# A change to a kernel

A Trainium2 kernel in Tile. Each change is traced through the code before it is run; then its result is given, and at the end why.

## The inputs

From the reference program:

~~~python
D_MODEL = 1024
BATCH = 1
SEQ = 128
DEPTH = 2
DEC_BATCH = 1
DEC_SEQ = 256
PAST_LEN = 128
GRID_W = 64
Q_BLOCK = 128
ROPE_BASE = 10000.0
EPS = 1e-6
A_HEADS = 4
A_KV_HEADS = 2
A_HEAD_DIM = 64
B_HEADS = 4
B_KEY_DIM = 32
B_VAL_DIM = 64
B_GATE_RANK = 16
B_GATE_NORM = 16.0
B_CHUNK = 64
C_HEADS = 4
C_HEAD_DIM = 32
D_HEADS = 4
D_NOPE_DIM = 64
D_ROPE_DIM = 32
D_V_DIM = 64
D_Q_RANK = 192
D_KV_RANK = 128
N_BRANCH = 4
BRANCH_WIDTH = 256
D_FF = 2816
CONV_W = 3
kernel_name = 'hybrid_diffusion_prefix_trunk_step'
~~~

The reference program's inputs, by name, type and shape:

~~~text
x_prompt: float32 [1, 128, 1024]
x_sample: float32 [1, 256, 1024]
c: float32 [1, 1024]
cache_a_k: float32 [1, 2, 128, 2, 64]
cache_a_v: float32 [1, 2, 128, 2, 64]
state_b_fwd: float32 [1, 2, 4, 32, 64]
state_b_bwd: float32 [1, 2, 4, 32, 64]
cache_c_k: float32 [1, 2, 128, 4, 2, 32]
cache_c_v: float32 [1, 2, 128, 4, 64]
cache_d_ckv: float32 [1, 2, 128, 128]
cache_d_krope: float32 [1, 2, 128, 32]
c_ctx: float32 [1024]
w_mod: float32 [2, 1024, 6144]
b_mod: float32 [2, 6144]
norm1_g: float32 [2, 1024]
norm2_g: float32 [2, 1024]
w_in: float32 [2, 1024, 6528]
a_qnorm_g: float32 [2, 64]
a_knorm_g: float32 [2, 64]
b_gate_w_fwd: float32 [2, 16, 128]
b_gate_b_fwd: float32 [2, 128]
b_gate_w_bwd: float32 [2, 16, 128]
b_gate_b_bwd: float32 [2, 128]
b_onorm_g: float32 [2, 64]
c_lq1: float32 [2, 32]
c_lk1: float32 [2, 32]
c_lq2: float32 [2, 32]
c_lk2: float32 [2, 32]
c_onorm_g: float32 [2, 64]
d_qnorm_g: float32 [2, 192]
d_w_uq: float32 [2, 192, 384]
d_kvnorm_g: float32 [2, 128]
d_w_ukv: float32 [2, 128, 512]
w_branch: float32 [2, 4, 256, 1024]
w_out: float32 [2, 1024, 1024]
w_ffu: float32 [2, 1024, 2816]
w_ffg: float32 [2, 1024, 2816]
conv_w: float32 [2, 3, 2816]
conv_b: float32 [2, 2816]
w_ffd: float32 [2, 2816, 1024]
final_g: float32 [1024]
~~~

## The kernel

This version passes the check below. Parts that the changes do not touch are left out, as marked.

~~~python
import math
from collections import deque
import numpy as np
import concourse.bass as bass
from concourse import mybir
from concourse._compat import with_exitstack
F32 = mybir.dt.float32
F32R = mybir.dt.float32r
I32 = mybir.dt.int32
U8 = mybir.dt.uint8
AF = mybir.ActivationFunctionType
ALU = mybir.AluOpType
AX = mybir.AxisListType
PSUM = bass.MemoryType.PSUM
L = 2
NT = 384
EPS = 1e-6
NF = 22
FD = (8, 7, 7)
SEG = ((0, 128), (128, 384))
CS0 = dict(ident=(0, 128), ones=(128, 128), sel=(256, 2), cvec=(258, 16))
NCS0 = 274
CST = dict(trif=(0, 128), trib=(128, 128), bd=(256, 256), cos_a=(512, 128), sin_a=(640, 128), cos_c=(768, 64),
           sin_c=(832, 64), eye2=(896, 32))
NCST = 928
VEC = dict(n1=(0, 8), n2=(8, 8), bmod=(16, 96), cw=(112, 66), cb=(178, 22), fg=(200, 8))
NVEC = 208
GAN = dict(ga=(0, 128), gb=(128, 64), gc=(192, 64), gdq=(256, 192), gdk=(448, 128), lqk=(576, 128), avc=(704, 128))
NGAN = 832
PKD = dict(uq0=(0, 384), uq1=(384, 384), ukv=(768, 512))
PKE = dict(sf=(0, 256), sb=(256, 256), gw=(512, 256))
NPKD, NPKE = 1280, 768
NMSK = 128 + 5 * 32
FK = 3
NU = NT + 2
RC = (0.6127977038364543, -2.043313830363309, 1.8766171890415242)
BACKLOG = 2500.0
class Clock:
    def __init__(self):
        self.t = dict(P=0.0, V=0.0, S=0.0, G=0.0)
        self.ready, self.touch, self.slots = {}, {}, {}
        self.mark = 0.0
# ... lines 43 to 58 left out
    def note(self, eng, fn, args, kw):
        aps = [(k, v) for k, v in list(enumerate(args)) + list(kw.items()) if isinstance(v, bass.AP)]
        if not aps:
            return
# ... lines 63 to 82 left out
    def __init__(self, clk, key, eng):
        self.clk, self.key, self.eng = clk, key, eng
    def __getattr__(self, fn):
        f = getattr(self.eng, fn)
        def go(*args, **kw):
            self.clk.note(self.key, fn, args, kw)
            return f(*args, **kw)
        return go
class Chain:
    def __init__(self, clk):
        self.clk, self.q, self.ready, self.cond = clk, deque(), 0.0, None
    def can(self):
        t = self.clk.t
        return (bool(self.q) and (self.cond is None or self.cond()) and self.ready <= t["P"]
                and max(t["V"], t["S"]) <= t["P"] + BACKLOG)
    def step(self, done):
        name, gen = self.q[0]
        self.clk.mark = 0.0
        try:
            self.cond = next(gen)
        except StopIteration:
            self.cond = None
            done.add(name)
            self.q.popleft()
        self.ready = self.clk.mark
@with_exitstack
def trunk_kernel(es, tc, a, o):
    nc = tc.nc
    clk = Clock()
    V, S, G, PE = (Engine(clk, k, e) for k, e in zip("VSGP", (nc.vector, nc.scalar, nc.gpsimd, nc.tensor)))
    prog, units = [], []
    def plan(us, fn):
        units.extend(us)
        prog.append(fn)
    cp = es.enter_context(tc.tile_pool(name="cp", bufs=1))
    wp = es.enter_context(tc.tile_pool(name="wp", bufs=1))
    ps = es.enter_context(tc.tile_pool(name="ps", bufs=1, space=PSUM))
    wk = es.enter_context(tc.tile_pool(name="wk", bufs=1))
    dp = es.enter_context(tc.tile_pool(name="dp", bufs=1, space=bass.MemoryType.DRAM))
    def T(pool, shape, tag, dt=F32, bufs=1):
        return pool.tile(shape, dt, tag=tag, name=tag, bufs=bufs)
    NB = dict(d=3, m=4, x=1)
    live = {k: [] for k in NB}
    held = set()
    def ptile(tag, hold=False):
        t = ps.tile([128, 512], F32, tag=tag, name=tag, bufs=NB[tag])
        lv = live[tag]
        if len(lv) >= NB[tag]:
            free = [n for n in lv if n not in held] or lv
            old = min(free, key=lambda n: clk.touch.get(n, 0.0))
            lv.remove(old)
            clk.slots[t.name] = clk.touch.get(old, 0.0)
        lv.append(t.name)
        if hold:
            held.add(t.name)
        return t
    def dtile():
        return ptile("d")
    def mtile(hold=False):
        return ptile("m", hold)
    def drop(t):
        held.discard(t.name)
    cs0 = T(cp, [128, NCS0], "cs0")
    cst = T(cp, [128, NCST], "cst")
    msk = T(cp, [128, NMSK], "msk", U8)
    uu = [(T(cp, [128, NU], f"hh{k}", F32R), T(cp, [128, NU], f"hl{k}", F32R)) for k in range(8)]
    hh = [u[:, :NT] for u, _ in uu]
    hl = [u[:, :NT] for _, u in uu]
    hx = [(hh[k], hl[k]) for k in range(8)]
    sums = T(cp, [128, NT], "sums")
    vec = [T(cp, [128, NVEC], f"vec{l}") for l in range(L)]
    modT = [T(cp, [128, 48, 2], f"mod{l}") for l in range(L)]
    cact = T(cp, [128, 8, 32], "cact")
    xd = T(dp, [128, 8 * NT], "xd")
    def view(t, lay, name):
        s, n = lay[name]
        return t[:, s:s + n]
    def C(name):
        return view(cs0, CS0, name) if name in CS0 else view(cst, CST, name)
    def VV(l, name):
        return view(vec[l], VEC, name)
    ident = C("ident")
    xs = [None] * 8
    def xtile(k):
        xs[k] = T(cp, [128, NT], "xs", bufs=8)
        return xs[k]
    RB, HB, AHEAD = 3, 3, 2
    raw, wh, wl = {}, {}, {}
    st = dict(dma=0, conv=0, use=0)
    def issue_dma():
        i = st["dma"]
        src, n = units[i]
        t = T(wp, [128, 1280], "raw", bufs=RB)
        nc.sync.dma_start(t[:, :n], src)
        raw[i] = t
        st["dma"] += 1
    def prefetch():
        while st["dma"] < len(units) and len(raw) < RB:
            issue_dma()
    def issue_conv():
        i = st["conv"]
        n = units[i][1]
        prefetch()
        h = T(wp, [128, 1280], "wh", F32R, bufs=HB)
        lo = T(wp, [128, 1280], "wl", F32R, bufs=HB)
        S.copy(h[:, :n], raw[i][:, :n])
        sub(lo[:, :n], raw[i][:, :n], h[:, :n].bitcast(F32))
        wh[i], wl[i] = h, lo
        raw.pop(i)
        st["conv"] += 1
        prefetch()
    def getw(ahead=AHEAD):
        i = st["use"]
        st["use"] += 1
        while st["conv"] <= min(i + ahead, len(units) - 1):
            issue_conv()
        return wh.pop(i), wl.pop(i)
    def mul(out, x, y):
        V.tensor_tensor(out, x, y, op=ALU.mult)
    def add(out, x, y):
        V.tensor_tensor(out, x, y, op=ALU.add)
    def sub(out, x, y):
        V.tensor_tensor(out, x, y, op=ALU.subtract)
    def mm(out, lhsT, rhs, start, stop):
        PE.matmul(out, lhsT=lhsT, rhs=rhs, start=start, stop=stop)
    def fm(out, w, col, xv, first=True, last=True):
        h, lo = w
        n = len(xv)
        for i, (xh, xl) in enumerate(xv):
            c = slice(col + 128 * i, col + 128 * i + 128)
            mm(out, h[:, c], xh, first and i == 0, False)
            mm(out, lo[:, c], xh, False, False)
            mm(out, h[:, c], xl, False, last and i == n - 1)
            if i % 3 == 2 and i < n - 1:
                yield
    def tmaj(out, w, col, n, k, t, start, stop):
        h, lo = w
        tk = slice(128 * t, 128 * t + 128)
        mm(out, hh[k][:, tk], h[:, col:col + n], start, False)
        mm(out, hl[k][:, tk], h[:, col:col + n], False, False)
        mm(out, hh[k][:, tk], lo[:, col:col + n], False, stop)
    def rsqrt(y, x, t, u):
        def prod(f, c):
            if f is None:
                V.tensor_scalar(u, x, c, None, op0=ALU.mult)
            elif t.free_size() <= 4:
                for i in range(t.free_size()):
                    V.scalar_tensor_tensor(t[:, i], y[:, i], u[:, i], y[:, i], op0=ALU.mult, op1=ALU.mult)
            else:
                mul(t, y, y)
                mul(t, t, u)
        V.tensor_scalar(t.bitcast(I32), x.bitcast(I32), 1, None, op0=ALU.logical_shift_right)
        prod(None, RC[0])
        V.tensor_scalar(y.bitcast(I32), t.bitcast(I32), -1.0, float(0x5F3759DF), op0=ALU.mult, op1=ALU.add)
        prod(y, None)
        V.scalar_tensor_tensor(t, t, RC[1], t, op0=ALU.add, op1=ALU.mult)
        prod(None, -0.5)
        V.scalar_tensor_tensor(y, t, RC[2], y, op0=ALU.add, op1=ALU.mult)
        prod(y, None)
        V.scalar_tensor_tensor(y, t, 1.5, y, op0=ALU.add, op1=ALU.mult)
    cm = {"fin": deque()}
    chains = [Chain(clk), Chain(clk)]
    done = set()
    def pump():
        for c in chains:
            if c.can():
                c.step(done)
    def finish(name):
        while name not in done:
            tgt = next(c for c in chains if any(n == name for n, _ in c.q))
            for c in chains:
                if c is not tgt and c.can():
                    c.step(done)
            assert tgt.cond is None or tgt.cond()
            tgt.step(done)
    def dense(gen):
        for _ in gen:
            pump()
    def split(h, lo, src):
        S.copy(h, src)
        sub(lo, src, h.bitcast(F32))
    def mod_setup():
        cv = C("cvec").rearrange("p (k m) -> p k m", k=8)
        th = T(wk, [128, 8, 2], "th0")
        V.memset(cact, 0.0)
        S.activation(th, cv, AF.Tanh, scale=0.5)
        V.scalar_tensor_tensor(th, th, 1.0, cv, op0=ALU.add, op1=ALU.mult)
        V.tensor_scalar(cact[:, :, 0:2], th, 0.5, None, op0=ALU.mult)
    def mod_fix(l, g, c0, c1):
        d = modT[l][:, 8 * g + c0:8 * g + c1]
        if g in (1, 4):
            n = VV(l, "n1" if g == 1 else "n2")[:, c0:c1].unsqueeze(2).to_broadcast([128, c1 - c0, 2])
            V.scalar_tensor_tensor(d, d, 1.0, n, op0=ALU.add, op1=ALU.mult)
        if g == 2:
            V.tensor_scalar(d, d, 0.5, None, op0=ALU.mult)
    def mod_stream(l, groups, slots):
        box, todo = {}, [(g, k) for g in groups for k in range(8)]
        def load():
            n = len(box.setdefault("q", [])) + box.get("n", 0)
            if n < len(todo):
                g, k = todo[n]
                t = slots(n)
                nc.sync.dma_start(t, a["wmod"][l, 128 * k:128 * k + 128, 1024 * g:1024 * g + 1024])
                box["q"].append(t)
        def pre(depth):
            for _ in range(depth):
                load()
            return iter(())
        def part(g, k):
            if k == 0:
                box["p"] = ptile("x")
            w = box["q"].pop(0)
            box["n"] = box.get("n", 0) + 1
            for c in range(4):
                mm(box["p"][32 * c:32 * c + 32, :256], cact[:, k], w[:, 256 * c:256 * c + 256], k == 0, k == 7)
            load()
            if k == 7:
                box["sb"] = T(wk, [128, 256], "modsb")
                V.tensor_copy(box["sb"], box["p"][:, :256])
            return iter(())
        def turn(g):
            q = ptile("x")
            for i in range(2):
                PE.transpose(q[:, 128 * i:128 * i + 128], box["sb"][:, 128 * i:128 * i + 128], ident)
            src = q[:, :256].rearrange("p (q c m) -> p c q m", q=2, c=4)[:, :, :, 0:2]
            bm = VV(l, "bmod").rearrange("p (g c q m) -> p g c q m", g=6, c=4, q=2)[:, g]
            add(modT[l][:, 8 * g:8 * g + 8].rearrange("p (c q) m -> p c q m", c=4), src, bm)
            mod_fix(l, g, 0, 8)
            return iter(())
        r = [([], lambda: pre(2 if l == 0 else 4))]
        for g in groups:
            for k in range(8):
                r.append(([], lambda g=g, k=k: part(g, k)))
            r.append(([], lambda g=g: turn(g)))
        return r
    def weave(tasks, mods, every=1, skip=0):
        mods = list(mods)
        for i, (us, fn) in enumerate(tasks):
            plan(us, fn)
            if i >= skip and (i - skip) % every == 0 and mods:
                plan(*mods.pop(0))
        for m in mods:
            plan(*m)
    def sumsq(k):
        if k == 0:
            S.activation(sums, xs[k], AF.Square)
        else:
            t = T(wk, [128, 1024], "sq", bufs=2)[:, :NT]
            S.activation(t, xs[k], AF.Square)
            if k < 7:
                cm["fin"].append(lambda: add(sums, sums, t))
            else:
                cm["sq7"] = t
    def small(shape, tag):
        n = math.prod(shape)
        t = T(wk, [128, 24], tag)[:, :n]
        if len(shape) == 3:
            return t.rearrange("p (a b c) -> p a b c", a=shape[0], b=shape[1])
        return t.rearrange("p (a b) -> p a b", a=shape[0])
    def rstd_a():
        p = mtile()
        for t in range(3):
            mm(p[:, 2 * t:2 * t + 2], sums[:, 128 * t:128 * t + 128], C("ones")[:, 0:2], True, True)
        ms = small([3, 1], "rm")
        V.tensor_scalar(ms, p[:, 0:6].rearrange("p (t m) -> p t m", m=2)[:, :, 0:1], 1.0 / 1024, EPS, op0=ALU.mult, op1=ALU.add)
        cm["ms"] = ms
    def rstd_b():
        p, ms = mtile(), cm["ms"]
        for t in range(3):
            mm(p[:, 2 * t:2 * t + 2], cm["sq7"][:, 128 * t:128 * t + 128], C("ones")[:, 0:2], True, True)
        V.scalar_tensor_tensor(ms, p[:, 0:6].rearrange("p (t m) -> p t m", m=2)[:, :, 0:1], 1.0 / 1024, ms, op0=ALU.mult, op1=ALU.add)
        cm["y"] = small([3, 1], "ry")
        rsqrt(cm["y"], ms, small([3, 1], "rt"), small([3, 1], "ru"))
    def rstd_c():
        b = ptile("x")
        for t in range(3):
            mm(b[:, 128 * t:128 * t + 128], cm["y"][:, t].to_broadcast([128, 128]), ident, True, True)
        return b
    def unorm(l, k, gi, si):
        t = T(wk, [128, 1024], "sq", bufs=2)[:, :NU]
        for m, (s, e) in enumerate(SEG):
            V.tensor_scalar(t[:, s:e], xs[k][:, s:e], modT[l][:, 8 * gi + k, m:m + 1], None, op0=ALU.mult)
        V.tensor_copy(t[:, NT:NU], modT[l][:, 8 * si + k])
        uh, ul = uu[k]
        S.copy(uh, t)
        cm["fin"].append(lambda: sub(ul, t, uh.bitcast(F32)))
    def fins():
        while cm["fin"]:
            cm["fin"].popleft()()
    def u_units(l, key):
        def part(u):
            if u == 0:
                cm["up"] = [mtile(), mtile()]
            h, lo = getw(1)
            for kk in range(4):
                k = 4 * u + kk
                uh, ul = uu[k]
                for i in range(2):
                    c = slice(256 * kk + 128 * i, 256 * kk + 128 * i + 128)
                    p = cm["up"][i][:, :NU]
                    mm(p, h[:, c], uh, k == 0, False)
                    mm(p, lo[:, c], uh, False, False)
                    mm(p, h[:, c], ul, False, k == 7)
                if k == 0:
                    rstd_a()
                if k == 2:
                    rstd_b()
                    fins()
                    issue_conv()
                if k == 3:
                    cm["b"] = rstd_c()
                    cm["bs"] = T(wk, [128, NT], "tmpA")
                    S.copy(cm["bs"], cm["b"][:, :NT])
                yield
        return [([(a[key][l, u], 1024)], lambda u=u: part(u)) for u in range(2)]
    def u_evac(i, dst, scale=1.0):
        p = cm["up"][i]
        sh = T(wk, [128, 2], "ush%d" % i)
        V.tensor_scalar(sh, p[:, NT:NU], scale, None, op0=ALU.mult)
        mul(dst, p[:, :NT], cm["bs"])
        for m, (s, e) in enumerate(SEG):
            if m == i:
                V.tensor_scalar(dst[:, s:e], dst[:, s:e], scale, sh[:, m:m + 1], op0=ALU.mult, op1=ALU.add)
            else:
                S.activation(dst[:, s:e], dst[:, s:e], AF.Identity, scale=scale, bias=sh[:, m:m + 1])
    def norm_h(l, k, gi, si, b):
        t = T(wk, [128, 1024], "sq", bufs=2)[:, :NT]
        for m, (s, e) in enumerate(SEG):
            V.scalar_tensor_tensor(t[:, s:e], xs[k][:, s:e], modT[l][:, 8 * gi + k, m:m + 1], b[:, s:e], op0=ALU.mult, op1=ALU.mult)
        for m, (s, e) in enumerate(SEG):
            S.activation(hh[k][:, s:e], t[:, s:e], AF.Identity, bias=modT[l][:, 8 * si + k, m:m + 1])
        for m, (s, e) in enumerate(SEG):
            V.scalar_tensor_tensor(hl[k][:, s:e], t[:, s:e], modT[l][:, 8 * si + k, m:m + 1], hh[k][:, s:e].bitcast(F32),
                                   op0=ALU.add, op1=ALU.subtract)
    def rope(z, h, n, cos, sin, tmp):
        half = n // 4
        for t in range(2):
            zv = z[:, t].rearrange("p h (c s e) -> p h c s e", c=2, s=2)
            tv = tmp[:, t].rearrange("p h (c s e) -> p h c s e", c=2, s=2)
            sv = sin[:, n * t:n * t + n].rearrange("p (c s e) -> p c s e", c=2, s=2)
            for s in range(2):
                mul(tv[:, :, :, s], zv[:, :, :, 1 - s], sv[:, :, s].unsqueeze(1).to_broadcast([128, h, 2, half]))
        mul(z, z, cos.rearrange("p (t n) -> p t n", t=2).unsqueeze(2).to_broadcast([128, 2, h, n]))
        add(z, z, tmp)
    def headnorm(dst, src, n, gains):
        g, h = dst.shape[1:3]
        ms = small([g, h, 1], "rm")
        y = small([g, h, 1], "ry")
        t_ = small([g, h, 1], "rt")
        sq = T(wk, [128, g, h, n], "tmpA")
        S.activation(sq, src, AF.Square)
        V.tensor_reduce(ms, sq, AX.X, ALU.add)
        V.tensor_scalar(ms, ms, 1.0 / n, EPS, op0=ALU.mult, op1=ALU.add)
        rsqrt(y, ms, t_, small([g, h, 1], "ru"))
        mul(dst, src, y.to_broadcast([128, g, h, n]))
        for h0, h1, gain in gains:
            mul(dst[:, :, h0:h1], dst[:, :, h0:h1], gain.unsqueeze(1).unsqueeze(1).to_broadcast([128, g, h1 - h0, n]))
    def pipe(items, stages):
        for s in range(len(items) + len(stages) - 1):
            for j in reversed(range(len(stages))):
                if 0 <= s - j < len(items):
                    stages[j](items[s - j])
            yield
    def E(c):
        return T(mx, [128, NT], "e" + c, bufs=6 if c == "1" else 7)
    def outs(env, j):
        if "o" + j not in env:
            env["o" + j] = (T(mx, [128, 2, NT], "oh", F32R, bufs=2), T(mx, [128, 2, NT], "ol", F32R, bufs=2))
        return env["o" + j]
    def attn(c, prep, qT, kT, v, o2):
        box = {}
        def scores(it):
# ... lines 455 to 465 left out
            else:
# ... lines 467 to 469 left out
                n, e = 1, E(c).unsqueeze(1)
            m1 = T(mx, [128, n], "m1" + c + str(n), bufs=3)
            s1 = T(mx, [128, n], "s1" + c + str(n), bufs=3)
            V.tensor_reduce(m1, pv, AX.X, ALU.max, negate=True)
            for i in range(n):
                S.activation(e[:, i], pv[:, i], AF.Exp, bias=m1[:, i:i + 1], accum_out=s1[:, i:i + 1])
            box[it] = (e, s1)
        def norm(it):
            if it[1] == "p":
                return
            e, s1 = box[it]
            V.reciprocal(s1, s1)
            for i in range(e.shape[1]):
                V.tensor_scalar(e[:, i], e[:, i], s1[:, i:i + 1], None, op0=ALU.mult)
        def tr(it):
            h, t = it
            if t == "p":
                return
            e, _ = box.pop(it)
            f = e.rearrange("p h k -> p (h k)")
            nc_ = f.shape[1] // 128
# ... lines 491 to 496 left out
        def pv_(it):
# ... lines 498 to 502 left out
            out = box["out"]
            pT = box.pop(("T", it))
            if t == 0:
                for i in range(2):
# ... lines 507 to 521 left out
    def tr_evac(dst, srcs, rows=128, scale=None):
        p = mtile()
        for i, s in enumerate(srcs):
            PE.transpose(p[:rows, 128 * i:128 * i + 128], s, ident)
        n = 128 * len(srcs)
        if scale is None:
            S.copy(dst, p[:rows, :n])
        else:
            S.mul(dst, p[:rows, :n], scale)
    def tr_keys(kT, srcs):
        p = mtile()
        for t in range(3):
            PE.transpose(p[:, 128 * t:128 * t + 128], srcs[t], ident)
        S.copy(kT[:, 0:128], p[:, 0:128])
        S.copy(kT[:, 256:512], p[:, 128:384])
    def mixer_a(l, env):
# ... lines 538 to 545 left out
        G.dma_start(o["ak"][l], z[:, 0, 256:384])
        tmp = T(wk, [128, 2, 6, 64], "tmpA")
        rope(qk[:, 1:3], 6, 64, C("cos_a"), C("sin_a"), tmp)
        yield
# ... lines 550 to 555 left out
        def qf(h, t):
            kv, g = h // 2, h % 2
            return qT[64 * kv:64 * kv + 64, g, 128 * t:128 * t + 128]
        def kf(h, s, e):
            kv = h // 2
            return kT[64 * kv:64 * kv + 64, s:e]
        def vf(h, c):
            kv = h // 2
            if c == 1:
                return avc[:, 64 * kv:64 * kv + 64]
            t = 0 if c == 0 else c - 1
            return z[:, t, 384 + 64 * kv:448 + 64 * kv]
        yield from attn("1", None, qf, kf, vf, lambda: outs(env, "A"))
    def mixer_d(l, env):
        z, gan = env["zD"], env["gan"]
# ... lines 571 to 579 left out
        t_ = small([3, 2, 1], "rt")
        junk = T(wk, [128, 192], "tmpA")
        for t in range(3):
            S.activation(junk, z[:, t, 0:192], AF.Square, accum_out=ms[:, t, 0])
# ... lines 584 to 587 left out
        for t in range(3):
            V.scalar_tensor_tensor(z[:, t, 0:192], z[:, t, 0:192], y[:, t, 0], view(gan, GAN, "gdq"), op0=ALU.mult, op1=ALU.mult)
            V.scalar_tensor_tensor(z[:, t, 224:352], z[:, t, 224:352], y[:, t, 1], view(gan, GAN, "gdk"),
                                   op0=ALU.mult, op1=ALU.mult)
        tmp = T(wk, [128, 2, 1, 32], "tmpA")
        rope(z[:, 1:3, 192:224].unsqueeze(2), 1, 32, C("cos_c"), C("sin_c"), tmp)
        gT = env["gT"]
# ... lines 595 to 607 left out
        for t in range(3):
# ... lines 609 to 611 left out
            S.mul(q[:, t], p[:, :384].rearrange("p (h d) -> p h d", h=4), 96 ** -0.5)
            yield lambda: True
        tmp = T(wk, [128, 2, 4, 32], "tmpA")
        rope(q[:, 1:3, :, 64:96], 4, 32, C("cos_c"), C("sin_c"), tmp)
        vv = T(mx, [128, 4, 256], "s4")
# ... lines 617 to 622 left out
        def vf(h, c):
            return vv[:, c, 64 * h:64 * h + 64]
        cur = {}
        def prep(h):
            i = h % 2
            if i == 0:
                cur["k"] = T(mx, [96, 2, 512], "k4")
                cur["q"] = T(mx, [96, 2, NT], "q32")
                kT = cur["k"]
                for s, e, src in ((0, 128, dT1[64:96, 0:128]), (128, 256, krc[64:96]), (256, 512, dT1[64:96, 128:384])):
                    V.tensor_copy(kT[64:96, :, s:e], src.unsqueeze(1).to_broadcast([32, 2, e - s]))
            p = mtile()
            mm(p[0:64, :], ukv[:, 64 * h:64 * h + 64], cT, True, True)
            S.copy(cur["k"][0:64, i], p[0:64, :])
            tr_evac(cur["q"][:, i], [q[:, t, h] for t in range(3)], rows=96)
        def qf(h, t):
            return cur["q"][:, h % 2, 128 * t:128 * t + 128]
        def kf(h, s, e):
            return cur["k"][:, h % 2, s:e]
        yield from attn("2", prep, qf, kf, vf, lambda: outs(env, "D"))
    def out_T(d, env, j):
        for q in range(2):
            p = mtile()
            for t in range(3):
                PE.transpose(p[:, 128 * t:128 * t + 128], d[:, t, 2 * q:2 * q + 2].rearrange("p h d -> p (h d)"), ident)
            oh, ol = outs(env, j)
            split(oh[:, q], ol[:, q], p[:, :NT])
            yield
    def mixer_c(l, env):
# ... lines 652 to 681 left out
        def vf(h, c):
            if c == 1:
                return cvc[:, 64 * h:64 * h + 64]
            t = 0 if c == 0 else c - 1
            return zv[:, t, 64 * h:64 * h + 64]
        oc = T(mx, [128, 3, 4, 64], "oc")
        box = {}
        def dims(t):
            return (128, 0) if t == 0 else (384, 128)
# ... lines 691 to 706 left out
        def norm(it):
            nk, _ = dims(it[1])
            (e0, e1), s1 = box[it]
            V.reciprocal(s1, s1)
            mul(s1[:, 1:2], s1[:, 1:2], nlam)
            V.tensor_scalar(e1[:, :nk], e1[:, :nk], s1[:, 1:2], None, op0=ALU.mult)
            V.scalar_tensor_tensor(e0[:, :nk], e0[:, :nk], s1[:, 0:1], e1[:, :nk], op0=ALU.mult, op1=ALU.add)
        def tr(it):
            nk, _ = dims(it[1])
            e0 = box.pop(it)[0][0]
            p = mtile()
            for c in range(nk // 128):
                PE.transpose(p[:, 128 * c:128 * c + 128], e0[:, 128 * c:128 * c + 128], ident)
            at = E("1")
            S.copy(at[:, :nk], p[:, :nk])
            box["T", it] = at
        def pv_(it):
            h, t = it
            nt = dims(t)[0] // 128
            at = box.pop(("T", it))
            if t == 0:
                box["o"] = mtile(True)
            po = box["o"]
            for c in range(nt):
                mm(po[:, 64 * t:64 * t + 64], at[:, 128 * c:128 * c + 128], vf(h, c + (t > 0)), c == 0, c == nt - 1)
            if t == 2:
                S.copy(oc[:, :, h], po[:, :192].rearrange("p (t d) -> p t d", t=3))
                drop(po)
        yield from pipe([(h, t) for h in range(4) for t in range(3)], [scores, norm, tr, pv_])
        headnorm(oc, oc, 64, ((0, 4, gc),))
        yield lambda: "bA" in done
        yield from out_T(oc, env, "C")
    def mixer_b(l, env):
        gan, qk, gT = env["gan"], env["bqk"], env["gT"]
        pk = T(mx, [128, NPKE], "pk")
        G.dma_start(pk, a["pke"][l])
        yield lambda: "zB" in done
        z = env["zB"]
        gw = view(pk, PKE, "gw")
# ... lines 746 to 752 left out
        S.activation(u, u, AF.Exp, scale=-1.0)
        S.activation(u, u, AF.Ln, bias=1.0)
        V.scalar_tensor_tensor(x, x, 0.0, u, op0=ALU.min, op1=ALU.subtract)
        yield
        bF = T(mx, [128, NT], "dT0")
# ... lines 758 to 765 left out
        srcs = ((0, bF, 127), (0, bB, 0), (1, bF, 127), (2, bB, 0))
        for i, (t, b, last) in enumerate(srcs):
            c = slice(128 * t, 128 * t + 128)
            S.activation(kd[:, i], b[:, c], AF.Exp, scale=-1.0, bias=b[:, 128 * t + last:128 * t + last + 1])
        for i, (t, b, last) in enumerate(srcs):
            mul(kd[:, i], kd[:, i], qk[:, 1, 128 * t:128 * t + 128])
        gl = T(mx, [128, 2], "gl")
# ... lines 773 to 775 left out
        qs = T(mx, [128, 4, 128], "rt2")
        for i, (t, b) in enumerate(((1, bF), (1, bB), (2, bF), (2, bB))):
            S.activation(qs[:, i], b[:, 128 * t:128 * t + 128], AF.Exp)
        for i, t in enumerate((1, 1, 2, 2)):
            mul(qs[:, i], qs[:, i], qk[:, 0, 128 * t:128 * t + 128])
        p = mtile()
# ... lines 782 to 787 left out
        kvp = T(mx, [128, 2, 256], "q32")
        for i, (t, b, last) in enumerate(srcs):
            p = mtile()
            mm(p[:, :256], kdt[:, i], z[:, t, 0:256], True, True)
# ... lines 792 to 803 left out
        box = {}
        def factors(lv):
# ... lines 806 to 815 left out
            rb = b[:, :, 1, 0:1].to_broadcast([128, nb, w])
            sub(e[0][:, :, 1], f[:, :, 1], rf)
            sub(e[0][:, :, 0], b[:, :, 0], rb)
            sub(e[1][:, :, 0], rf, f[:, :, 0])
            sub(e[1][:, :, 1], rb, b[:, :, 1])
            S.activation(ex, ex, AF.Exp)
            mul(ex, ex, qk)
# ... lines 823 to 871 left out
        S.activation(th, rz, AF.Tanh, scale=0.5)
        V.tensor_scalar(th, th, 1.0, 0.5, op0=ALU.add, op1=ALU.mult)
# ... lines 874 to 876 left out
        mul(ob, ob, th)
        yield lambda: "bD" in done
        yield from out_T(ob, env, "B")
    def w_ad(l, env, mods):
        box = {}
        slots = ("pk", "rt2", "s4", "k4", "rt1")
        q = []
        def modload(i):
            tag = slots[i % len(slots)]
            t = T(mx, [128, 1024], tag)
            nc.sync.dma_start(t, a["wmp"][i // 2, i % 2])
            q.append(t)
        def modmm(k):
            p = mtile()
            w = [q.pop(0), q.pop(0)]
            for kk in range(8):
                c = kk % 4
                mm(p[32 * c:32 * c + 32, :256], cact[:, kk], w[kk // 4][:, 256 * c:256 * c + 256], kk < 4, kk >= 4)
            sb = T(wk, [128, 256], "modsb")
            S.copy(sb, p[:, :256])
            box["m", k] = (p, sb)
            for i in range(2):
                if box["i"] < 16:
                    modload(box["i"])
                    box["i"] += 1
        def modsel(k):
            p, sb = box.pop(("m", k))
            for i in range(2):
                mm(p[:, 256 + 2 * i:258 + 2 * i], sb[:, 128 * i:128 * i + 128], C("sel"), True, True)
            for i in range(2):
                add(modT[l][:, 8 * i + k], p[:, 256 + 2 * i:258 + 2 * i], VV(l, "bmod")[:, 2 * (8 * i + k):2 * (8 * i + k) + 2])
                mod_fix(l, i, k, k + 1)
        def start():
            if mods:
                box["i"] = 5
                for i in range(2):
                    modload(i)
                nc.sync.dma_start(vec[0], a["vec"][0])
                for k in range(8):
                    nc.sync.dma_start(xtile(k), a["x"][:, NT * k:NT * k + NT])
                issue_dma()
                for i in range(2, 4):
                    modload(i)
                issue_dma()
                modload(4)
                modmm(0)
                modsel(0)
                for k in range(8):
                    sumsq(k)
                    fins()
                rstd_a()
                rstd_b()
                modmm(1)
                cm["b"] = rstd_c()
                issue_conv()
            box["b"] = cm["b"]
            norm_h(l, 0, 1, 0, box["b"])
            if mods:
                modsel(1)
            yield
        def part(k):
            if k == 0:
                box["a"] = [dtile() for _ in range(3)]
                box["d"] = [mtile() for _ in range(2)]
            if k < 7:
                norm_h(l, k + 1, 1, 0, box["b"])
            if mods and k < 6:
                modmm(k + 2)
            if mods and k in (1, 2, 3, 4):
                if k == 1:
                    nc.sync.dma_start(cst, a["cst"])
                elif k == 2:
                    nc.sync.dma_start(env["gan"], a["gan"][0])
                elif k == 3:
                    box["mf"] = T(wk, [128, NMSK], "tmpA")
                    nc.sync.dma_start(box["mf"], a["msk"])
                    nc.sync.dma_start(vec[1], a["vec"][1])
                else:
                    V.tensor_copy(msk, box["mf"])
            w = getw(1 if l and k < 2 else AHEAD)
            if l and k < 2:
                u_evac(k, env["bqk"][:, k], 1.0 if k else 32 ** -0.5)
            for t in range(3):
                if k == 0 and t == 2:
                    box["d"].append(mtile())
                tmaj(box["a"][t][:, :512], w, 0, 512, k, t, k == 0, k == 7)
                tmaj(box["d"][t][:, :384], w, 512, 384, k, t, k == 0, k == 7)
                yield
            if mods and k < 6:
                modsel(k + 2)
        def evac():
            for t in range(3):
                S.copy(env["zA"][:, t], box["a"][t])
                V.tensor_copy(env["zD"][:, t], box["d"][t][:, :384])
            yield
        plan([], start)
        for k in range(8):
            plan([(a["wad"][l, k], 896)], lambda k=k: part(k))
        plan([], evac)
    def w_tm(env, name, key, l, n, nu):
        box = {}
        per = 8 // nu
        def part(u):
            if u == 0:
                box["p"] = [dtile() for _ in range(3)]
            w = getw()
            for i in range(per):
                k = u * per + i
                for t in range(3):
                    tmaj(box["p"][t][:, :n], w, i * n, n, k, t, k == 0, k == 7)
                    if n > 256:
                        yield
                if n <= 256:
                    yield
            if u == nu - 1:
                for t in range(3):
                    (V.tensor_copy if t == 1 else S.copy)(env[name][:, t], box["p"][t][:, :n])
                done.add(name)
        return [([(a[key][l, u], per * n)], lambda u=u: part(u)) for u in range(nu)]
    def w_bqk(env, l):
        box = {}
        def part(u):
            if u == 0:
                box["p"] = [dtile(), dtile()]
            h, lo = getw()
            for kk in range(4):
                k = 4 * u + kk
                for i in range(2):
                    c = slice(256 * kk + 128 * i, 256 * kk + 128 * i + 128)
                    p = box["p"][i][:, :NT]
                    mm(p, h[:, c], hh[k], k == 0, False)
                    mm(p, lo[:, c], hh[k], False, False)
                    mm(p, h[:, c], hl[k], False, k == 7)
                yield
            if u == 1:
                for i in range(2):
                    S.mul(env["bqk"][:, i], box["p"][i][:, :NT], 1.0 if i else 32 ** -0.5)
        return [([(a["wbqk"][l, u], 1024)], lambda u=u: part(u)) for u in range(2)]
    def branch(l, j, i, env):
        merged = env["m"]
        def part(k):
            if k == 0:
                finish("ABCD"[j] + str(l))
                if i == 3:
                    merged["h"] = [(T(mx, [128, 4, NT], t, F32R), 4) for t in ("zC", "zA")]
                    merged["l"] = [(T(mx, [128, n, NT], t, F32R), n) for t, n in (("zV", 2), ("zD", 3), ("rt2", 3))]
            oh, ol = env["o" + "ABCD"[j]]
            ox = [(oh[:, q], ol[:, q]) for q in range(2)]
            w = getw()
            p = dtile()
            yield from fm(p[:, :NT], w, 0, hx)
            g = T(mx, [128, NT], "gt")
            S.activation(g, p[:, :NT], AF.Tanh, scale=0.5)
            yield
            p = dtile()
            yield from fm(p[:, :NT], w, 1024, ox)
            t = T(cp, [128, NT], "xs", bufs=8) if i == 0 else T(mx, [128, NT], "gp")
            V.scalar_tensor_tensor(t, g, 1.0, p[:, :NT], op0=ALU.add, op1=ALU.mult)
            if i == 0:
                merged["f"][k] = t
            elif i < 3:
                add(merged["f"][k], merged["f"][k], t)
            else:
                add(t, merged["f"][k], t)
                nc.sync.dma_start(xtile(k), a["x"][:, NT * k:NT * k + NT] if l == 0 else xd[:, NT * k:NT * k + NT])
                two = []
                for part_ in ("h", "l"):
                    q = k
                    for tl, n in merged[part_]:
                        if q < n:
                            two.append(tl[:, q])
                            break
                        q -= n
                split(two[0], two[1], t)
                merged["x"].append(tuple(two))
            if k == 7:
                done.add("b" + "ABCD"[j])
            yield
        return [([(a["wgb"][l, 8 * i + k], 1280)], lambda k=k: part(k)) for k in range(8)]
    def resid(l, g, d, p):
        for m, (s, e) in enumerate(SEG):
            V.scalar_tensor_tensor(xs[d][:, s:e], p[:, s:e], modT[l][:, 8 * g + d, m:m + 1], xs[d][:, s:e], op0=ALU.mult, op1=ALU.add)
        sumsq(d)
    def w_out(l, env):
        def part(d):
            w = getw()
            fins()
            p = dtile()
            yield from fm(p[:, :NT], w, 0, env["m"]["x"])
            resid(l, 2, d, p)
            unorm(l, d, 4, 3)
            yield
        return [([(a["wo"][l, d], 1024)], lambda d=d: part(d)) for d in range(8)]
    def conv(l, f, p):
        cw = VV(l, "cw").rearrange("p (w f) -> p w f", w=3)
        c = T(fp, [128, NT], "fc", bufs=4)
        S.activation(c, p, AF.Identity, scale=cw[:, 1, f:f + 1], bias=VV(l, "cb")[:, f:f + 1])
        for s, e in SEG:
            V.scalar_tensor_tensor(c[:, s + 1:e], p[:, s:e - 1], cw[:, 0, f:f + 1], c[:, s + 1:e], op0=ALU.mult, op1=ALU.add)
            V.scalar_tensor_tensor(c[:, s:e - 1], p[:, s + 1:e], cw[:, 2, f:f + 1], c[:, s:e - 1], op0=ALU.mult, op1=ALU.add)
        S.activation(c, c, AF.Gelu_apprx_tanh)
        return c
    def glu(env, f, c, p):
        mul(c, c, p)
        split(env["ah"][:, f], env["al"][:, f], c)
    def ffn_first(l, env):
        box = {}
        def start():
            norm_h(l, 0, 4, 3, cm["b"])
            box["p"] = [dtile(), dtile(), dtile(), mtile(), mtile()]
            yield
        def part(k):
            if k < 7:
                norm_h(l, k + 1, 4, 3, cm["b"])
            w = getw(1 if k < 2 else AHEAD)
            h, lo = w
            if k < 2:
                box[k] = T(fp, [128, NT], "pu", bufs=2)
                u_evac(k, box[k])
            for i in range(2 * FK):
                if k == 0 and i == 5:
                    box["p"].append(mtile())
                c = slice(128 * i, 128 * i + 128)
                p = box["p"][i][:, :NT]
                mm(p, h[:, c], hh[k], k == 0, False)
                mm(p, lo[:, c], hh[k], False, False)
                mm(p, h[:, c], hl[k], False, k == 7)
            yield
            if k == 2:
                box["c"] = conv(l, 0, box[0])
            if k == 3:
                glu(env, 0, box["c"], box[1])
            if k == 7:
                env["late"] = deque(lambda f=f: late(f) for f in range(FK))
                env["late"].popleft()()
        def late(f):
            c = conv(l, 1 + f, box["p"][2 * f][:, :NT])
            glu(env, 1 + f, c, box["p"][2 * f + 1][:, :NT])
        return [([], start)] + [([(a["wf0"][l, k], 256 * FK)], lambda k=k: part(k)) for k in range(8)]
    def ffn_up(l, env):
        box = {}
        def up(f):
            w = getw()
            p = mtile() if f == FK + 1 else dtile()
            yield from fm(p[:, :NT], w, 0, hx)
            if env["late"]:
                env["late"].popleft()()
            box["c"] = conv(l, f, p[:, :NT])
            yield
        def gate(f):
            w = getw()
            p = dtile()
            yield from fm(p[:, :NT], w, 0, hx)
            if env["late"]:
                env["late"].popleft()()
            glu(env, f, box["c"], p[:, :NT])
            yield
        r = []
        for f in range(FK + 1, NF):
            for i, fn in enumerate((up, gate)):
                r.append(([(a["wf"][l, 2 * (f - FK - 1) + i], 1024)], lambda fn=fn, f=f: fn(f)))
        return r
    def ffn_down(l, env):
        def part(d, i):
            f0 = sum(FD[:i])
            if i == 0:
                env["p"] = dtile()
            w = getw()
            fins()
            xv = [(env["ah"][:, f], env["al"][:, f]) for f in range(f0, f0 + FD[i])]
            yield from fm(env["p"][:, :NT], w, 0, xv, i == 0, i == len(FD) - 1)
            if i == len(FD) - 1:
                resid(l, 5, d, env["p"])
                if l + 1 < L:
                    G.dma_start(xd[:, NT * d:NT * d + NT], xs[d])
                    unorm(l + 1, d, 1, 0)
            yield
        return [([(a["wfd%d" % i][l, d], 128 * FD[i])], lambda d=d, i=i: part(d, i)) for d in range(8) for i in range(len(FD))]
    mx = fp = None
    def opener(env, l):
        def fn():
            nonlocal mx
            cm["mx"] = tc.tile_pool(name="mx", bufs=1)
            mx = cm["mx"].__enter__()
            done.clear()
            env["gan"] = T(mx, [128, NGAN], "gan")
            if l:
                G.dma_start(env["gan"], a["gan"][l])
            env["zA"] = T(mx, [128, 3, 512], "zA")
            env["zD"] = T(mx, [128, 3, 384], "zD")
            env["zC"] = T(mx, [128, 3, 512], "zC")
            env["zV"] = T(mx, [128, 3, 256], "zV")
            env["bqk"] = T(mx, [128, 2, NT], "bqk")
            env["gT"] = T(mx, [33, NT], "gT")
            return iter(())
        return fn
    def begin(env, l):
        def fn():
            chains[0].q.extend([("A" + str(l), mixer_a(l, env)), ("C" + str(l), mixer_c(l, env))])
            chains[1].q.extend([("D" + str(l), mixer_d(l, env)), ("B" + str(l), mixer_b(l, env))])
            return iter(())
        return fn
    def zb(env, l):
        def fn():
            finish("A" + str(l))
            env["zB"] = T(mx, [128, 3, 512], "zA")
            return iter(())
        return fn
    def closer(env):
        def fn():
            nonlocal fp
            cm["mx"].__exit__(None, None, None)
            cm["fp"] = tc.tile_pool(name="fp", bufs=1)
            fp = cm["fp"].__enter__()
            env["ah"] = T(fp, [128, NF, NT], "act_h", F32R)
            env["al"] = T(fp, [128, NF, NT], "act_l", F32R)
            return iter(())
        return fn
    def fclose():
        cm["fp"].__exit__(None, None, None)
        return iter(())
    for l in range(L):
# ... lines 1199 to 1204 left out
        plan([], begin(env, l))
        mods = mod_stream(0, (2, 3, 4, 5), lambda n: T(wk, [128, 1024], "sq", bufs=2)) if l == 0 else []
        weave(w_tm(env, "zC", "wcqk", l, 512, 4) + w_tm(env, "zV", "wcv", l, 256, 2) + ([] if l else w_bqk(env, l)), mods[:9])
        plan([], zb(env, l))
        weave(w_tm(env, "zB", "wbvr", l, 512, 4), mods[9:13])
        weave(branch(l, 0, 0, env) + branch(l, 3, 1, env) + branch(l, 2, 2, env) + branch(l, 1, 3, env), mods[13:])
        weave(w_out(l, env) + u_units(l, "wu"), [])
        plan([], closer(env))
        mods = mod_stream(1, range(6), lambda n: T(fp, [128, 1024], "mraw", bufs=4)) if l == 0 else []
        if mods:
            plan(*mods.pop(0))
        weave(ffn_first(l, env) + ffn_up(l, env) + ffn_down(l, env), mods, 1, 10)
    nc.sync.dma_start(cs0, a["cs0"])
    mod_setup()
    for fn in prog:
        dense(fn())
    assert st["use"] == len(units)
    fclose()
    rstd_a()
    rstd_b()
    b = rstd_c()
    yp = es.enter_context(tc.tile_pool(name="yp", bufs=8))
    for k in range(8):
        y = T(yp, [128, NT], "y", bufs=8)
        V.scalar_tensor_tensor(y, xs[k], VV(0, "fg")[:, k:k + 1], b[:, :NT], op0=ALU.mult, op1=ALU.mult)
        (nc.sync if k % 2 else nc.scalar).dma_start(o["y"][:, NT * k:NT * k + NT], y)
_OUTS = dict(y=(128, 8 * NT), ak=(L, 128, 128), av=(L, 128, 128), bf=(L, 128, 64), bb=(L, 128, 64), ck=(L, 128, 256),
             cv=(L, 128, 256), ckv=(L, 128, 128), kr=(L, 128, 32))
def _constants():
    f = np.float32
    c, c0 = np.zeros((128, NCST), f), np.zeros((128, NCS0), f)
    def put(name, v):
        s, n = (CS0 if name in CS0 else CST)[name]
        (c0 if name in CS0 else c)[:, s:s + n] = v
# ... lines 1239 to 1248 left out
    for nm, d in (("a", 64), ("c", 32)):
        half = d // 4
        inv = (f(10000.0) ** (-np.arange(half, dtype=f) / f(half))).astype(f)
        co, si = np.zeros((256, d), f), np.zeros((256, d), f)
        for r in range(2):
            ang = (pos[r][:, None] * inv[None, :]).astype(f)
            for s in range(2):
                q = slice(r * 2 * half + s * half, r * 2 * half + (s + 1) * half)
                co[:, q] = np.cos(ang)
                si[:, q] = np.sin(ang) * (1 if s else -1)
        put("cos_" + nm, co.reshape(2, 128, d).transpose(1, 0, 2).reshape(128, 2 * d))
        put("sin_" + nm, si.reshape(2, 128, d).transpose(1, 0, 2).reshape(128, 2 * d))
    m = np.zeros((128, NMSK), f)
    def xor_mask(w, n):
        s, t = i[:, None], i[None, :n]
        return (s // (2 * w) == t // (2 * w)) & (s // w != t // w)
    m[:, 0:128] = xor_mask(32, 128)
    for lv in range(5):
        m[:, 128 + 32 * lv:160 + 32 * lv] = np.tile(xor_mask(16 >> lv, 32)[:32], (4, 1))
    return c0, c, m
def _pack(x):
# ... lines 1270 to 1276 left out
    def fmv(v):
        return v.reshape(L, -1, 128).transpose(0, 2, 1)
    def put(t, lay, name, v, r0=0, r1=128):
        s, n = lay[name]
        t[:, r0:r1, s:s + n] = v
# ... lines 1282 to 1289 left out
    def bc(v):
        return v[:, None, :]
# ... lines 1292 to 1334 left out
    def ktile(v, per):
        n = v.shape[2]
        return v.reshape(L, 8 // per, per, 128, n).transpose(0, 1, 3, 2, 4).reshape(L, 8 // per, 128, per * n)
# ... lines 1338 to 1341 left out
    def ctile(v, kt):
        return v.reshape(L, kt, 128, -1, 128).transpose(0, 3, 2, 1, 4)
# ... lines 1344 to 1354 left out
    f0 = 0
    for i, n in enumerate(FD):
        d["wfd%d" % i] = fd[:, :, :, f0:f0 + n].reshape(L, 8, 128, 128 * n)
        f0 += n
# ... lines 1359 to 1362 left out
def kernel(**inputs):
# ... lines 1364 to 1369 left out
    a = {k: nc.dram_tensor(k + "_in", v.shape, mybir.dt.from_np(v.dtype), kind="ExternalInput").ap() for k, v in arrays.items()}
    o = {k: nc.dram_tensor(k + "_out", s, F32, kind="ExternalOutput").ap() for k, s in _OUTS.items()}
# ... lines 1372 to 1383 left out
~~~

## The check

Each version is built for the chip and then run in the instruction-level simulator with its race detector on. The run must end, and the outputs must be finite and agree with the reference within bounds. A version can fail by a data race, a semaphore race, a deadlock, NaN or inf, wrong values, a read of memory that it has not written, or a refusal by the build. The simulator fills memory that was never written with NaN and refuses most reads of bytes that still belong to an earlier tile. Tile gives a tile its slot at its first write; tiles of one tag take their slots in the order in which the code first writes them, while other ready work may be reordered; a deadlock over slots is found when the kernel is built. The race detector takes semaphore waits and drains, with what follows from them, as order. Queue order serves between TensorE's matmuls and transposes, except in the row-tile case below; on another engine it does not order a compute instruction's write after an earlier compute instruction's read, whatever the distance. It also counts as data races, when nothing orders them, two engines on one PSUM bank and 32-partition quadrant, reads included; two matmuls from different row tiles of one tiling mode into one bank and quadrant; and two Pool instructions in which different Q7 cores both read or both write the same 16 partitions, the cores being counted from each operand's start partition. A wait on an engine's compute instruction covers its earlier compute instructions. Most reads of SBUF or PSUM bytes last written under another tensor's name are refused, padding included.

## Change 1, to the kernel above

~~~diff
--- before.py
+++ after.py
@@ -167,7 +167,7 @@
         xs[k] = T(cp, [128, NT], "xs", bufs=8)
         return xs[k]
     RB, HB, AHEAD = 3, 3, 2
-    raw, wh, wl = {}, {}, {}
+    raw, wh, wl, pend = {}, {}, {}, deque()
     st = dict(dma=0, conv=0, use=0)
     def issue_dma():
         i = st["dma"]
@@ -186,16 +186,24 @@
         h = T(wp, [128, 1280], "wh", F32R, bufs=HB)
         lo = T(wp, [128, 1280], "wl", F32R, bufs=HB)
         S.copy(h[:, :n], raw[i][:, :n])
-        sub(lo[:, :n], raw[i][:, :n], h[:, :n].bitcast(F32))
         wh[i], wl[i] = h, lo
-        raw.pop(i)
         st["conv"] += 1
-        prefetch()
+        pend.append(i)
+    def flush():
+        while pend:
+            i = pend.popleft()
+            n = units[i][1]
+            sub(wl[i][:, :n], raw[i][:, :n], wh[i][:, :n].bitcast(F32))
+            raw.pop(i)
+            prefetch()
     def getw(ahead=AHEAD):
         i = st["use"]
         st["use"] += 1
+        flush()
         while st["conv"] <= min(i + ahead, len(units) - 1):
             issue_conv()
+        if i in pend:
+            flush()
         return wh.pop(i), wl.pop(i)
     def mul(out, x, y):
         V.tensor_tensor(out, x, y, op=ALU.mult)
@@ -257,6 +265,7 @@
             tgt.step(done)
     def dense(gen):
         for _ in gen:
+            flush()
             pump()
     def split(h, lo, src):
         S.copy(h, src)
@@ -405,15 +414,20 @@
                 V.tensor_scalar(dst[:, s:e], dst[:, s:e], scale, sh[:, m:m + 1], op0=ALU.mult, op1=ALU.add)
             else:
                 S.activation(dst[:, s:e], dst[:, s:e], AF.Identity, scale=scale, bias=sh[:, m:m + 1])
-    def norm_h(l, k, gi, si, b):
-        t = T(wk, [128, 1024], "sq", bufs=2)[:, :NT]
-        for m, (s, e) in enumerate(SEG):
-            V.scalar_tensor_tensor(t[:, s:e], xs[k][:, s:e], modT[l][:, 8 * gi + k, m:m + 1], b[:, s:e], op0=ALU.mult, op1=ALU.mult)
-        for m, (s, e) in enumerate(SEG):
-            S.activation(hh[k][:, s:e], t[:, s:e], AF.Identity, bias=modT[l][:, 8 * si + k, m:m + 1])
-        for m, (s, e) in enumerate(SEG):
-            V.scalar_tensor_tensor(hl[k][:, s:e], t[:, s:e], modT[l][:, 8 * si + k, m:m + 1], hh[k][:, s:e].bitcast(F32),
-                                   op0=ALU.add, op1=ALU.subtract)
+    def norm_h(l, k, gi, si, b, lag=1):
+        def lo(k, t):
+            for m, (s, e) in enumerate(SEG):
+                V.scalar_tensor_tensor(hl[k][:, s:e], t[:, s:e], modT[l][:, 8 * si + k, m:m + 1], hh[k][:, s:e].bitcast(F32),
+                                       op0=ALU.add, op1=ALU.subtract)
+        if k < 8:
+            t = T(wk, [128, 1024], "sq", bufs=2)[:, :NT]
+            for m, (s, e) in enumerate(SEG):
+                V.scalar_tensor_tensor(t[:, s:e], xs[k][:, s:e], modT[l][:, 8 * gi + k, m:m + 1], b[:, s:e], op0=ALU.mult, op1=ALU.mult)
+            for m, (s, e) in enumerate(SEG):
+                S.activation(hh[k][:, s:e], t[:, s:e], AF.Identity, bias=modT[l][:, 8 * si + k, m:m + 1])
+            cm["fin"].append(lambda: lo(k, t))
+        while len(cm["fin"]) > (lag if k < 7 else 0):
+            cm["fin"].popleft()()
     def rope(z, h, n, cos, sin, tmp):
         half = n // 4
         for t in range(2):
@@ -933,13 +947,16 @@
             norm_h(l, 0, 1, 0, box["b"])
             if mods:
                 modsel(1)
+            else:
+                norm_h(l, 1, 1, 0, box["b"])
             yield
         def part(k):
             if k == 0:
                 box["a"] = [dtile() for _ in range(3)]
                 box["d"] = [mtile() for _ in range(2)]
-            if k < 7:
-                norm_h(l, k + 1, 1, 0, box["b"])
+            step = 1 if mods else 2
+            if k + step < 8:
+                norm_h(l, k + step, 1, 0, box["b"])
             if mods and k < 6:
                 modmm(k + 2)
             if mods and k in (1, 2, 3, 4):
@@ -1059,8 +1076,8 @@
         sumsq(d)
     def w_out(l, env):
         def part(d):
+            fins()
             w = getw()
-            fins()
             p = dtile()
             yield from fm(p[:, :NT], w, 0, env["m"]["x"])
             resid(l, 2, d, p)
@@ -1083,11 +1100,12 @@
         box = {}
         def start():
             norm_h(l, 0, 4, 3, cm["b"])
+            norm_h(l, 1, 4, 3, cm["b"])
             box["p"] = [dtile(), dtile(), dtile(), mtile(), mtile()]
             yield
         def part(k):
-            if k < 7:
-                norm_h(l, k + 1, 4, 3, cm["b"])
+            if k < 6:
+                norm_h(l, k + 2, 4, 3, cm["b"])
             w = getw(1 if k < 2 else AHEAD)
             h, lo = w
             if k < 2:
@@ -1102,9 +1120,9 @@
                 mm(p, lo[:, c], hh[k], False, False)
                 mm(p, h[:, c], hl[k], False, k == 7)
             yield
-            if k == 2:
+            if k == 5:
                 box["c"] = conv(l, 0, box[0])
-            if k == 3:
+            if k == 6:
                 glu(env, 0, box["c"], box[1])
             if k == 7:
                 env["late"] = deque(lambda f=f: late(f) for f in range(FK))
@@ -1141,8 +1159,8 @@
             f0 = sum(FD[:i])
             if i == 0:
                 env["p"] = dtile()
+            fins()
             w = getw()
-            fins()
             xv = [(env["ah"][:, f], env["al"][:, f]) for f in range(f0, f0 + FD[i])]
             yield from fm(env["p"][:, :NT], w, 0, xv, i == 0, i == len(FD) - 1)
             if i == len(FD) - 1:
~~~

### Trace

1. Hunks in order.
 - Weight conversion: a new deque `pend`. `issue_conv` keeps `S.copy` into `wh`, while the `sub` into `wl`, `raw.pop` and the trailing `prefetch` move to `flush`. Tags `raw`, `wh`, `wl`, three slots each.
 - `getw` flushes first, and again if its own unit is pending.
 - `dense` flushes after every yield.
 - `norm_h`: the `hl[k]` writes become a closure in `cm["fin"]`, popped with a lag of one. Tag `sq`, two slots.
 - `w_ad`: lookahead of two when `mods` is empty.
 - `w_out`, `ffn_down`: `fins()` before `getw()`.
 - `ffn_first`: lookahead of two; the `conv` and `glu` of unit 0 move to k = 5 and 6 (tags `pu`, `fc`).

2. Can `issue_conv` meet a missing `raw[i]`? Raw entries now stay until `flush`, and `prefetch` runs only while `len(raw) < RB`. First trip, layer 0: two `issue_dma`, then `issue_conv` prefetches unit 2 and converts 0; pend=[0], raw={0,1,2}. The yield in `start` makes `dense` flush: `wl[0]` is written, raw 0 popped, unit 3 fetched. `part(0)` calls `getw(2)`: units 1 and 2 are converted from raw={1,2,3}, pend=[1,2]. Both keys exist. A middle trip converts one unit after a flush, with raw full. The widest later jump is `getw(1)` followed by `getw(AHEAD)` at k = 2: `flush()` empties pend, raw holds three, two are converted. Three unflushed conversions followed by a fourth would be needed for a KeyError, and the leading `flush()` prevents that.

3. Does `u_units` break it with its extra `issue_conv()`? At u = 0, `getw(1)` leaves at most one pending; the yields at k = 0 and 1 flush it. At k = 2 the extra conversion goes in alone, and the following yield flushes it. Next, u = 1 needs no conversion, since conv already covers its i + 1. Nothing accumulates.

4. Is `wl[i]` always written before the matmuls of unit i? If i is still pending after the loop, `if i in pend: flush()` writes it before `wl.pop(i)`. If not, an earlier flush did. `flush` reads `wl[i]` and `wh[i]` from the dicts, and only `getw` pops them, after that test, so the lookup cannot fail. At the last units the loop is capped by `len(units) - 1`, and flush continues to run first.

5. Slots of `wh`, `wl`, `raw`. The conversion of unit i+2 takes the `wh` slot of i-1. `getw(i)` runs when the generator of i-1 has ended, so all matmuls of i-1 are already in the code. `wl[i+2]` is first written later still, and in FIFO order, which matches the order of its tile creation. A raw DMA for unit j follows `raw.pop(j-3)`, which follows both readers (`S.copy` and `sub`). Every slot wait therefore points at earlier instructions; no cycle arises here.

6. Does the lag in `norm_h` leave `hl[k]` unwritten when it is read?
 Layer 0 (step 1): `start` puts fin=[lo0], fin having been emptied by `fins()` after each `sumsq`. `part(0)` calls `norm_h(1)`: fin=[lo0,lo1], lo0 is popped, and then `tmaj` reads `hl[0]`. `part(3)` pops lo3 through `norm_h(4)`. `part(6)` calls `norm_h(7)`, whose limit is 0, so lo6 and lo7 both run before `part(7)`.
 Step 2: `start` queues 0 and 1 and pops lo0; `part(0)` with `norm_h(2)` pops lo1; `part(5)` with `norm_h(7)` empties the deque. Parts 6 and 7 find everything written. `ffn_first` has the same counts with `k < 6`.
 The closure captures that call's own `k` and `t`, so late binding does no harm.

7. `sq` has two slots: can the held `t` deadlock it? At `norm_h(k)`, `t_k` is written while only lo(k-1) is outstanding; lo(k-2) was popped during the previous call. That is exactly two live tiles. The other users are `sumsq`, `unorm` and layer 0's `mod_stream` slots. The stream's `pre(2)` is woven after the first `w_tm` task, after `norm_h(7)` has emptied fin. `sq7` is read last in `rstd_b`, at k = 2 of `u_units` or in `start`, ahead of `norm_h(0)`. In `u_units`, `fins()` at k = 2 clears the `unorm(7)` closure, so FIFO popping in `norm_h` meets no foreign entries where the order is printed.

8. Early `norm_h(1)`: does it overwrite `hh[1]`, an alias of `uu[1]`, under the u matmuls? For the ffn, `w_out(l, env) + u_units(l, "wu")` is planned before `ffn_first`, so those reads are earlier in code and Tile orders the write behind them. The layer 1 placement of `w_ad` is in left-out lines 1199 to 1204; nothing printed contradicts the same order. `cm["b"]`, the single `x` bank, is read until part 5, and the mod stream's `ptile("x")` starts only after task 10 in the ffn, beyond part 5 at task 6. The new reads stop earlier than the old ones.

9. Modulation columns: layer 0's `norm_h(1)` needs `modsel(1)`, which `start` runs before its yield. Layer 1 and the ffn read columns completed beforehand by streams whose order is unchanged. The delayed lo reads `8 * si + k`, which later `modsel` calls with other k do not alter.

10. `ffn_first`: `box[0]` and `box[1]` occupy both `pu` slots until k = 5 and 6; only those two are allocated per layer. `box["c"]` is made at 5 and consumed at 6, before `late(0)` at 7; `fc` has four slots. `u_evac` still runs at k = 0 and 1, so the fifth chunk's `mtile` gets the bank that `cm["up"][0]` frees in `part(0)`. The PSUM timing is as required.

11. `fins()` before `getw()` in `w_out` and `ffn_down`: the queued `add(sums…)` and `sub(ul…)` only come earlier. For the final norm, the d = 6 add runs at part (7,0), and d = 7 goes through `sq7`; `sums` is complete before the closing `rstd_a`.

12. New operands: the delayed `sub` and `scalar_tensor_tensor` are the old instructions, SBUF only, on VectorE. The Trainium skill's VectorE page warns that the pipeline drain does not make a same-engine read-after-write safe; here the dependency on `wh` and `hh` is recorded through tiles, and Tile emits its semaphores. Two-input operands all start at partition 0, so the quadrant hang rule on that page is not met.

13. Does the altered emission order shift the mixers' interleaving? `pump` depends on `Clock`, whose `note` is left out, as are parts of the mixers. The moved V work changes when `can()` holds, but chain steps still respect `cond` and the `done` names. A tag conflict between chains cannot be excluded from unseen lines, and no printed line shows one.

14. Weighing: no fault was found. The riskiest access is the matmul read of `lo[:, c]` after the deferred `sub`, closed by `if i in pend: flush()`; next is `hl[7]`, closed by `(lag if k < 7 else 0)`. The forecast is a pass, with residual risk in the reshuffled chain interleaving.

Verdict before the run: it passes the check (chance of passing: 85 in 100).

### Result

The version passed the check.

## Why change 1 passed

A near version read memory that it had not written, or went out of bounds:

~~~text
RuntimeError: Attempt to read data for sbuf tensor mod0_93 (id: 28) accessed memory that's uninitialized
~~~

From that version to this one:

~~~diff
--- before.py
+++ after.py
@@ -948,5 +948,6 @@
             if mods:
                 modsel(1)
-            norm_h(l, 1, 1, 0, box["b"])
+            else:
+                norm_h(l, 1, 1, 0, box["b"])
             yield
         def part(k):
@@ -954,6 +955,7 @@
                 box["a"] = [dtile() for _ in range(3)]
                 box["d"] = [mtile() for _ in range(2)]
-            if k < 6:
-                norm_h(l, k + 2, 1, 0, box["b"])
+            step = 1 if mods else 2
+            if k + step < 8:
+                norm_h(l, k + step, 1, 0, box["b"])
             if mods and k < 6:
                 modmm(k + 2)
~~~

The easiest place to break was the longer lookahead of `norm_h` in `w_ad` on layer 0, where the modulation columns are made on the way. `norm_h(l, k, 1, 0, ...)` reads `modT[l]` columns 8 + k and k. For k from 2 on, only `modsel(k)`, called on layer 0 at the end of `part(k - 2)`, writes them.

`step = 1 if mods else 2` keeps the order. `part(0)` calls `norm_h` for 1, whose columns `modsel(1)` wrote in `start`. `part(5)` calls it for 6, written by `modsel(6)` in `part(4)`. `part(6)` calls it for 7, written by `modsel(7)` in `part(5)`.

The near version had `if k < 6:` with `norm_h(l, k + 2, ...)`. Its `part(0)` read columns 10 and 2 before the `modsel(2)` of that same `part(0)`. The message names `mod0_93`, which fits the tag `mod0`; the exact column is likely, since the message does not print it.

The deciding rule comes from the check and the message: a read placed in the code before the first write of its bytes finds uninitialized memory. Tile cannot order it behind a write traced later.

On a chip. No chip run of this version is shown, and a pass in the simulator leaves that open.

The trace in hindsight. The forecast was right, but its reason at the risky place is incomplete. Step 9 decides the case, and of layer 0's columns it checks only "layer 0's `norm_h(1)` needs `modsel(1)`". Columns for k = 2 to 7 went untraced, though they are where the near version failed, and step 14 does not rank this access.

Step 10 is false in "the fifth chunk's `mtile`": the test is `i == 5`, and `start` already holds five tiles, so it is the sixth.

Steps 8 and 13 rested on left-out lines (the layer 1 planning, `note`, the mixers). The run settles those doubts for the check: no slot deadlock or race was reported.

To carry over. When a lookahead over a producer loop is deepened, recount for every trip whether the operand's columns are written earlier in the code than the new read, not only for the first trip; one branch may make them beforehand and another as it goes.
